# A change to a kernel

A Trainium2 kernel in raw Bass. Each change is traced through the code before it is run; then its result is given, and at the end why.

## The inputs

From the reference program:

~~~python
D_MODEL = 1024
BATCH = 1
SEQ = 256
DEPTH = 1
N_HEADS_A = 8
HEAD_DIM = 64
WIDTH_A = N_HEADS_A * HEAD_DIM
IDX_HEADS = 8
IDX_DIM = 64
TOPK_MAX = 256
N_HEADS_B = 8
WIDTH_B = N_HEADS_B * HEAD_DIM
N_BUCKETS = 32
MAX_DISTANCE = 128
PEER_HEADS = 8
N_KEYS = 128
N_EXPERTS = N_KEYS * N_KEYS
PEER_QDIM = 256
PEER_HALF = PEER_QDIM // 2
PEER_TOPK = 16
Q_BLOCK = 128
TOK_CHUNK = 128
EPS = 1e-6
IN_SPLIT_SIZES = (WIDTH_A, WIDTH_A, WIDTH_A,
                  IDX_HEADS * IDX_DIM, IDX_DIM, IDX_HEADS,
                  WIDTH_B, WIDTH_B, WIDTH_B,
                  D_MODEL, D_MODEL)
IN_WIDTH = 3 * WIDTH_A + IDX_HEADS * IDX_DIM + IDX_DIM + IDX_HEADS + 3 * WIDTH_B + 2 * D_MODEL
MEM_LEN = 256
CONV_CH = D_MODEL // 4
MOBA_WIDTH = D_MODEL // 2
N_MOBA_HEADS = MOBA_WIDTH // HEAD_DIM
GLA_WIDTH = D_MODEL // 4
N_GLA_HEADS = 4
GLA_DV = GLA_WIDTH // N_GLA_HEADS
GLA_DK = GLA_DV // 2
GLA_KEY_WIDTH = N_GLA_HEADS * GLA_DK
GLA_GATE_RANK = 16
GLA_CHUNK = 64
def setup_inputs(seed=0):
    out = dict(first_inputs(seed))
    for name, value in second_inputs(seed + 1).items():
        if name != "x":
            out[name + "_2"] = value
    return out
def setup_inputs(seed=0):
    import zlib
    import numpy as np
    out = dict(_drawn_inputs(seed))
    spreads = {}
    factors = {'b_ada': 3.869,
     'norm1_g': 3.13,
     'norm2_g': 2.907,
     'sc_conv_b_2': 6.102,
     'gla_b_gate_2': 8.0,
     'gla_norm_g_2': 4.015,
     'norm_xattn_g_2': 8.0,
     'norm_mem_g_2': 7.302,
     'ffn_conv_b_2': 23.552,
     'norm_ffn_g_2': 8.0}
    for name, (base, spread) in spreads.items():
        noise = np.random.default_rng([zlib.crc32(name.encode()), seed]).standard_normal(out[name].shape)
        drawn = base * np.exp(spread * noise) if base else spread * noise
        out[name] = __import__('jax').numpy.asarray(drawn.astype(out[name].dtype))
    for name, factor in factors.items():
        out[name] = (out[name] * factor).astype(out[name].dtype)
    return out
~~~

## The kernel

This version passes the check below. Parts that the changes do not touch are left out, as marked.

~~~python
import math
from contextlib import ExitStack
import numpy as np
import concourse.bass as bass
from concourse import mybir
from concourse.alu_op_type import AluOpType as ALU
ACT = mybir.ActivationFunctionType
F32 = mybir.dt.float32
U32 = mybir.dt.uint32
F32R = mybir.dt.float32r
BF16 = mybir.dt.bfloat16
AX = mybir.AxisListType.X
T = 256
# ... lines 14 to 52 left out
class Plan:
# ... lines 54 to 65 left out
        turn, last, uses = {}, {}, {}
# ... lines 67 to 77 left out
        last, at, hi, raw = {}, {}, 0, 0
        order, newest, before = {}, None, ()
# ... lines 80 to 120 left out
    def products(self, stages):
# ... lines 122 to 127 left out
        for s in stages:
# ... lines 129 to 144 left out
            elif s[0] == "end":
# ... lines 146 to 148 left out
            elif s[0] == "nat":
# ... lines 150 to 263 left out
def build(nc, A, out, scratch, x_kept):
    with ExitStack() as ctx:
        V, S, G, TE, SP = nc.vector, nc.scalar, nc.gpsimd, nc.tensor, nc.sync
# ... lines 267 to 276 left out
        xT = sb("xT", [128, 8, T])
        H_all = sb("H", [128, 16 + 16 * T], F32R)
        H = H_all[:, 16:16 + 16 * T].rearrange("p (z k t) -> p z k t", z=2, k=8)
        cst = sb("cst", [128, 768])
# ... lines 281 to 321 left out
        ident, ones, tri_gt = cst[:, 0:128], cst[:, 128:256], cst[:, 256:384]
        up_strict, bd64, iota = cst[:, 384:512], cst[:, 512:640], cst[:, 640:768]
# ... lines 324 to 351 left out
        t_row = [z[:, 0:512].rearrange("p (a i b) -> p a i b", a=2, b=2) for z in tb]
        t_gate = [z[:, 512:2048].rearrange("p (z a i b) -> p z a i b", z=3, a=2, b=2) for z in tb]
# ... lines 354 to 400 left out
        t_neg, t_p, t_e, t_r, t_g, t_abs, t_y, t_mm, t_out, t_cp = (
            sem(n) for n in ("t_neg", "t_p", "t_e", "t_r", "t_g", "t_abs", "t_y", "t_mm", "t_out", "t_cp"))
# ... lines 403 to 420 left out
        def unscaled(q):
            return (Ym, H, MH)[q - 3], 8 * (q - 3)
# ... lines 423 to 444 left out
        def tensor_program(t):
# ... lines 446 to 448 left out
            def mm(o, l, r, start, stop):
                return TE.matmul(o, l, r, start=start, stop=stop, skip_group_check=True)
            def mm3(o, l, r, start, stop):
                mm(o, l[0], r[0], start, False)
                mm(o, l[0], r[1], False, False)
                return mm(o, l[1], r[0], False, stop)
            def claim(b):
                if freed[b]:
                    t.wait_ge(*freed[b])
                return banks[b]
            def ada_total():
# ... lines 460 to 464 left out
                o = claim(b)
                t.wait_ge(ada_done, 8 * g)
                t.wait_ge(cst_in, 16)
                for j in range(8):
                    last = mm(o[:, j:j + 1], ada_acc[:, (g - 1) % 2, j * 128:(j + 1) * 128], ones[:, 0:1], True, True)
# ... lines 470 to 487 left out
            def lin(name, ncols, rhs, need, kt=8, conc=3, after_block=None, after_unit=None, both=False, order=range(8), alone=0, begin=0):
                left = n = 0
                for p in range(begin, ncols // 2):
                    b = None
                    if both and p == begin:
# ... lines 493 to 495 left out
                        for k, j in steps:
                            if j not in two:
                                two[j] = unit(name, conc)
                                claim(b)
# ... lines 500 to 509 left out
                    for j in range(2):
                        for k in range(kt):
# ... lines 512 to 514 left out
                            if b is None:
                                b = bank_of[name, p]
                                claim(b)
# ... lines 518 to 529 left out
            def lin_nat(name, lhs, need, width):
                b2 = [bank_of[name, 0], bank_of[name, 1]]
                kk = UNIT // width
                for c in range(8 // kk):
                    wh, wl = unit(name)
                    for b in b2:
                        claim(b)
# ... lines 537 to 545 left out
            def one(name, rhs, need, p=0):
                wh, wl = unit(name)
                b = bank_of[name, p]
                claim(b)
# ... lines 550 to 558 left out
            hk, hkt = of(H), of_t(H)
            def normed(i):
                return lambda k: t.wait_ge(n_lo, 8 * scaled_before(i) + k + 1)
            def sum_up(q, src, first, last):
                mm(banks[7][:, 0:T], ones, src, first, last).then_inc(sq_sum, 1)
            def total(q):
                claim(7)
# ... lines 566 to 572 left out
            def attend(att, need, need_v=None):
# ... lines 574 to 576 left out
                def scores(p):
                    two = (2 * p, 2 * p + 1)
                    for it in two:
                        claim(att_bank[i0 + it, "s"])
                    need()
                    for i in range(2):
                        for it in two:
# ... lines 584 to 587 left out
                            last = mm(banks[b][:, i * 256:i * 256 + W], att["q"][rows, h // 2, tt * 128:(tt + 1) * 128],
# ... lines 589 to 592 left out
                def turned(it):
# ... lines 594 to 597 left out
                    claim(b)
                    t.wait_ge(a_sc, 2 * (i0 + it + 1))
                    for i in range(2):
                        for k in range(nk):
                            last = TE.transpose(banks[b][:, i * 256 + k * 128:i * 256 + k * 128 + 128], L[:, i, k * 128:(k + 1) * 128], ident)
                    last.then_inc(a_tr, 1)
                    freed[b] = (a_pt, i0 + it + 1)
                def values(p):
                    two = (2 * p, 2 * p + 1)
                    nk = att["nk"](its[2 * p][1])
                    if p % 2 == 0:
                        for b in y_banks:
                            claim(b)
# ... lines 611 to 613 left out
                    for i in range(2):
                        for k in range(nk):
                            for it in two:
# ... lines 617 to 619 left out
                                last = mm(banks[y_banks[i]][64 * par:64 * par + 64, tt * 128:(tt + 1) * 128], vN[:, k, 64 * h:64 * h + 64],
# ... lines 621 to 646 left out
            def keep_busy(n):
                t.wait_ge(cst_in, 16)
                o = claim(5)
                for _ in range(n):
                    mm(o[:, 0:T], ident, cst[:, 0:T], True, True)
            def bias_tables(heads):
                for h in heads:
                    o = claim(bias_bank[h])
                    t.wait_ge(oh_in, 16)
                    t.wait_ge(b_rep, h + 1)
                    mm(o[:, 0:384], ohs[:, 512 + 128 * h:640 + 128 * h], ohs[:, 0:384], True, True).then_inc(b_mm, 1)
# ... lines 658 to 662 left out
            claim(7)
# ... lines 664 to 676 left out
            def index_steps():
                yield
                b = 3
                claim(b)
                t.wait_ge(*evac("w_ki", 0))
                for tt in range(2):
                    last = TE.transpose(banks[b][:, 128 * tt:128 * tt + 128], wk[:, 128 * tt:128 * tt + 128], ident)
                last.then_inc(wi_t, 1)
                freed[b] = (wi_v, 1)
                for tt in range(2):
                    W = 128 * (tt + 1)
                    for g in range(2):
                        for par in range(2):
                            claim(index_bank[2 * g + par])
                        t.wait_ge(*evac("w_qi", 1))
                        t.wait_ge(*evac("w_ki", 0))
                        for i in range(2):
                            for par in range(2):
                                rows, h, b = slice(64 * par, 64 * par + 64), par + 4 * g + 2 * i, index_bank[2 * g + par]
                                last = mm(banks[b][:, i * 256:i * 256 + W], qi3[rows, h // 2, tt * 128:(tt + 1) * 128], kiT[rows, 0:W], True, True)
# ... lines 697 to 706 left out
            def stick_steps():
                yield
                yield
                for w in range(2):
                    for i in range(4):
                        h = 4 * w + i
                        r = slice(64 * (h % 2), 64 * (h % 2) + 64)
                        o = claim(2 + i)
                        t.wait_ge(*evac("w_qb", 1))
                        t.wait_ge(*evac("w_kb", 1))
                        mm(o[:, 0:256], kb3[r, h // 2, 0:128], qb3[r, h // 2, :], True, True)
                        mm(o[:, 256:384], kb3[r, h // 2, 128:256], qb3[r, h // 2, 128:256], True, True).then_inc(k_qk, 1)
                        freed[2 + i] = (k_lm, h + 1)
                    for _ in range(6):
                        yield
                    for i in range(4):
                        h = 4 * w + i
                        z2 = zs[i][2]
                        o = claim(6 + i % 2)
                        t.wait_ge(k_m1, h + 1)
                        mm(o[:, 0:256], tri_gt, z2[:, 0:256], True, False)
                        mm(o[:, 128:256], ones, z2[:, 256:384], False, True)
                        mm(o[:, 256:384], tri_gt, z2[:, 256:384], False, True).then_inc(k_cum, 1)
                        freed[6 + i % 2] = (k_suf, h + 1)
                        if i % 2:
                            yield
                    yield
                    yield
                    for p in range(2):
                        yb = 6 + p
                        claim(yb)
                        for i in (2 * p, 2 * p + 1):
                            h = 4 * w + i
                            z1 = zs[i][1]
                            o = banks[yb][64 * (h % 2):64 * (h % 2) + 64, :]
                            t.wait_ge(k_m2, h + 1)
                            t.wait_ge(*evac("w_vb", 1))
                            mm(o[:, 0:256], vb3[:, 0, 64 * h:64 * h + 64], z1[:, 0:256], True, False)
                            mm(o[:, 128:256], vb3[:, 1, 64 * h:64 * h + 64], z1[:, 256:384], False, True).then_inc(k_av, 1)
                        freed[yb] = (k_yl, 2 * w + p + 1)
                        yield
            jobs.start(stick_steps())
            lin("w_qa", 4, hk, mh)
            lin("w_ka", 4, hk, mh)
            lin_nat("w_va", hkt, mh, 512)
            def need_a():
                t.wait_ge(*evac("w_qa", 1))
                t.wait_ge(*evac("w_ka", 1))
                t.wait_ge(*evac("w_va", 1))
            def attend_a():
                for _ in range(8):
                    yield
                yield from attend(ATT_A, need_a)
            jobs.start(attend_a())
            lin("w_g", 16, hk, mh)
            lin("w_pb", 8, of(Yb), lambda k: t.wait_ge(k_yl, k + 1), kt=4)
            jobs.finish()
            while U[st["pos"]][0] == "w_ada":
                ada_unit()
            lin("w_pa", 8, of(Ya), lambda k: t.wait_ge(a_yl, k + 1), kt=4)
            lin("w_o", 8, hk, lambda k: t.wait_ge(mg_lo, k // 2 + 1), both=True, alone=6)
            total(1)
            ada_total()
            keep_busy(3)
            def key_scores(c):
                yield
                o = claim(c % 2)
                t.wait_ge(*evac("w_pq", c))
                t.wait_ge(sk_in, 16)
                z = qh[c % 3]
                for tt in range(2):
                    for j in range(2):
                        last = mm(o[:, (2 * tt + j) * 128:(2 * tt + j + 1) * 128], z[:, j * T + tt * 128:j * T + (tt + 1) * 128],
                                  skt[:, (2 * c + j) * 128:(2 * c + j + 1) * 128], True, True)
                last.then_inc(pk_mm, 1)
                freed[c % 2] = (pk_s, c + 1)
            lin("w_pq", 16, hk, normed(1), both=True, after_block=lambda c: jobs.start(key_scores(c)))
            jobs.finish()
            def turn_routes(tt):
                o = claim(3)
                t.wait_ge(rt_f, 2 * tt + 2)
                TE.transpose(o[:, 256:384], cv2[:, tt, :], ident)
                TE.transpose(o[:, 0:128], cpf[:, tt, 0, :], ident)
                TE.transpose(o[:, 128:256], cpf[:, tt, 1, :], ident).then_inc(rt_p, 1)
                freed[3] = (rt_m, tt + 1)
            def spread_gates(g):
                o = claim(g % 3)
                t.wait_ge(t_g, g + 1)
                if rows_on_act(g):
                    t.wait_ge(t_y, rows_before(g + 1))
                if g >= 3:
                    t.wait_ge(t_cp, g - 2)
                for i in range(4):
                    a, b = divmod(i, 2)
                    for z in range(3):
# ... lines 802 to 807 stand in the diff
                if n == TB0 - 4:
                    turn_routes(1)
                if 0 <= n - TB0 < 64:
                    spread_gates(n - TB0)
            lin("u", 128, hk, normed(1), after_unit=beside_u)
            jobs.finish()
            for b in range(4):
                claim(b)
            t.wait_ge(t_cp, 64)
            for i in range(128):
                if i == 85:
                    total(2)
                wh, wl = unit("v")
                t.wait_ge(c_lo, i + 1)
                hi, lo = cf[i % 8]
                for tt in range(2):
                    for d in range(2):
                        ts_, ds_ = slice(tt * 128, (tt + 1) * 128), slice(d * 512, (d + 1) * 512)
                        last = mm3(banks[2 * tt + d][:, :], (hi[:, ts_], lo[:, ts_]), (wh[:, ds_], wl[:, ds_]), i == 0, i == 127)
                last.then_inc(pe_done, 1)
            for i in range(4):
                freed[i] = (fn_a, i // 2 + 1) if i % 2 else (fn_v, i // 2 + 1)
            def memory(k, tt):
                return tuple(MH[:, z, k, tt * 128:(tt + 1) * 128] for z in range(2))
            def memory_keys(name):
                t.wait_ge(n_lo, 8 * 2 + 8)
                b = bank_of[name, 0]
                wh, wl = unit(name)
                claim(b)
                for k in range(8):
                    last = mm3(banks[b][:, 0:T], (wh[:, k * 128:(k + 1) * 128], wl[:, k * 128:(k + 1) * 128]), (MH[:, 0, k, :], MH[:, 1, k, :]), k == 0, k == 7)
                    if k == 7:
                        last.then_inc(pe_done, 1)
                        freed[b] = evac(name, 0)
                    yield
            def memory_values():
                b = bank_of["w2_xv", 0]
                for c in range(2):
                    wh, wl = unit("w2_xv")
                    claim(b)
                    for ki in range(4):
                        k = 4 * c + ki
                        for tt in range(2):
                            last = mm3(banks[b][:, tt * 256:(tt + 1) * 256], memory(k, tt), (wh[:, ki * 256:(ki + 1) * 256], wl[:, ki * 256:(ki + 1) * 256]), k == 0 and tt == 0, k == 7)
                        if ki == 3:
                            last.then_inc(pe_done, 1)
                        if k == 7:
                            freed[b] = evac("w2_xv", 0)
                        yield
            def fill(work, n):
                for _ in range(n):
                    next(work, None)
            keys = memory_keys("w2_xk")
            fill(keys, 5)
            for d in range(4):
                b = bank_of["fn", d]
                o = claim(b)
                t.wait_ge(fn_a, 2)
                t.wait_ge(fn_v, 2)
                for j in range(2):
                    for tt in range(2):
                        c = 2 * d + j
                        last = TE.transpose(o[:, j * T + tt * 128:j * T + (tt + 1) * 128], fn[:, tt * 1024 + c * 128:tt * 1024 + (c + 1) * 128], ident)
                last.then_inc(fn_t, 1)
                freed[b] = evac("fn", d)
            fill(keys, 3)
            claim(3)
            t.wait_ge(gf_done, 8)
            def sum_gained(k):
                t.wait_ge(sq_done, 8 * 3 + k + 1)
                mm(banks[3][:, 0:T], gf2[:, k, :], square_at(3, k), k == 0, k == 7).then_inc(s2_sum, 1)
            b = bank_of["w2_mq", 0]
            two = [unit("w2_mq") for j in range(2)]
            claim(b)
            def first_units(k):
                t.wait_ge(un_lo, k + 1)
                for j, (wh, wl) in enumerate(two):
                    last = mm3(banks[b][:, j * T:(j + 1) * T], (wh[:, k * 128:(k + 1) * 128], wl[:, k * 128:(k + 1) * 128]),
                               (Ym[:, 0, k, :], Ym[:, 1, k, :]), k == 0 and j == 0, k == 7)
                    if k == 7:
# ... lines 888 to 895 left out
            claim(7)
            for i in range(4):
# ... lines 898 to 901 left out
                last = mm(banks[7][:, 0:T], ones, sq3[:, 4 + i, :], i == 0, i == 3)
# ... lines 903 to 917 left out
            def gla_steps():
# ... lines 919 to 922 left out
                o = claim(6)
# ... lines 924 to 926 left out
                for tt in range(2):
                    o_ = o[:, tt * 128:(tt + 1) * 128]
                    mm(o_, lrT[0:16, tt * 128:(tt + 1) * 128], gt[0:16, 1280:1408], True, False)
                    last = mm(o_, ones[0:1, :], gt[0:1, 1408:1536], False, True)
# ... lines 931 to 933 left out
                o = claim(7)
                t.wait_ge(gc_in, 16)
                t.wait_ge(g_v, GV["la"])
                for tt in range(2):
                    last = mm(o[:, tt * 128:(tt + 1) * 128], la[:, tt * 128:(tt + 1) * 128], tri64, True, True)
# ... lines 939 to 943 left out
                for h in range(4):
                    if h >= 2:
                        t.wait_ge(g_p, h + 1)
                    for tt in range(2):
                        c = 256 * (h // 2) + tt * 128
                        last = mm(banks[6 + h % 2][:, c:c + 128], en[32 * h:32 * h + 32, tt * 128:(tt + 1) * 128],
# ... lines 950 to 953 left out
                for tt in range(2):
                    last = TE.transpose(banks[6][:, tt * 128:(tt + 1) * 128], kend[:, tt * 128:(tt + 1) * 128], ident)
# ... lines 956 to 959 left out
                for c in range(3):
                    r = slice(64 * (c % 2), 64 * (c % 2) + 64)
                    o = banks[6][:, 0:256] if c == 1 else banks[7][:, 128 * c:128 * c + 256]
                    mm(o, keN[r, (c // 2) * 128:(c // 2) * 128 + 128], gv[r, (c // 2) * 256:(c // 2) * 256 + 256],
# ... lines 964 to 966 left out
                for pr in range(2):
                    t.wait_ge(g_v, GV["S"] + 4)
                    b = 6 + pr
                    for tt in range(2):
                        for j in range(2):
                            h = 2 * pr + j
                            t.wait_ge(g_g, 2 * h + 2)
                            mm(banks[b][64 * j:64 * j + 64, tt * 128:(tt + 1) * 128], gv[:, tt * 256 + 64 * h:tt * 256 + 64 * h + 64],
                               AT[:, h, tt, :], tt == 0, False)
                    for c in range(1, 4):
                        last = mm(banks[b][:, c * 64:(c + 1) * 64], St[:, c - 1, pr * 128:(pr + 1) * 128], eb[:, c * 64:(c + 1) * 64], False, True)
# ... lines 978 to 980 left out
                mm(banks[6][:, :], bd64, gt[:, 0:512], True, True).then_inc(g_p, 1)
# ... lines 982 to 991 left out
            def mixed(k):
                if k < 2:
                    t.wait_ge(cv_lo, 1)
                elif k < 6:
# ... lines 996 to 1019 left out
            for j in range(2):
                wh, wl = unit("w_up", 6)
                claim(b)
# ... lines 1023 to 1033 left out
            claim(b)
# ... lines 1035 to 1040 left out
        def scalar_program(s):
            jobs = Jobs()
            st = {"pos": 0}
            def splits():
                for m in P.hi_at[st["pos"]]:
# ... lines 1046 to 1050 left out
                    elif m >= XL0 and P.buf[m] >= 3:
# ... lines 1052 to 1078 left out
            def square(q, k, src):
# ... lines 1080 to 1084 left out
                if k >= 4:
                    if q == 0:
                        s.wait_ge(sq_sum, sums_before(q) + k - 3)
                    elif q == 3:
# ... lines 1089 to 1120 left out
            def hi_of(i):
                return MH[:, 0, :, :] if i == 2 else H[:, 0, :, :]
# ... lines 1123 to 1134 left out
            def attend(att, first_need):
# ... lines 1136 to 1167 left out
                for k in range(n + 4):
# ... lines 1169 to 1172 left out
                    elif 0 <= k - 2 < n:
# ... lines 1174 to 1185 left out
            S.dma_start(cst[:, :], A["cst"]).then_inc(cst_in, 16)
# ... lines 1187 to 1274 left out
            for c in range(4):
                unit("w_pa")
                s.wait_ge(mg_sum, c + 1)
                S.copy(flat(H[:, 0, 2 * c:2 * c + 2, :]), sg[:, c * 512:(c + 1) * 512]).then_inc(mg_hi, 1)
# ... lines 1279 to 1302 left out
            def place_rows(g):
                z = t_row[g % 3]
# ... lines 1305 to 1517 left out
        def vector_program(v):
# ... lines 1519 to 1591 left out
            def norm_steps(i, src, gain, shift=None):
                for j in range(8 if shift is None else 10):
# ... lines 1594 to 1598 left out
                    if shift is not None and j >= 2:
                        v.wait_ge(n_hi, 8 * scaled_before(i) + j - 1)
                        V.scalar_tensor_tensor(out=H[:, 1, j - 2, :], in0=rT[:, ROW[(j - 2) % 4], :], scalar=shift(j - 2),
                                               in1=H[:, 0, j - 2, :].bitcast(F32), op0=ALU.add, op1=ALU.subtract).then_inc(n_lo, 1)
# ... lines 1603 to 1711 left out
            for j in range(8):
                v.wait_ge(n_hi, j + 1)
                V.scalar_tensor_tensor(out=H[:, 1, j, :], in0=xs3[:, j, :], scalar=mod[:, j:j + 1],
                                       in1=H[:, 0, j, :].bitcast(F32), op0=ALU.add, op1=ALU.subtract).then_inc(n_lo, 1)
# ... lines 1716 to 1816 left out
            for c in range(4):
# ... lines 1818 to 1824 left out
                V.tensor_tensor(flat(H[:, 1, 2 * c:2 * c + 2, :]), g, flat(H[:, 0, 2 * c:2 * c + 2, :]).bitcast(F32), ALU.subtract).then_inc(mg_lo, 1)
# ... lines 1826 to 1961 left out
            def place_gates(g):
# ... lines 1963 to 1966 left out
                if not rows_on_act(g):
                    V.tensor_tensor(t_row[g % 3], cols2, of_four(gp[:, 1, :], g), ALU.is_equal).then_inc(t_r, 1)
                v.wait_ge(t_e, g + 1)
                for z in range(3):
                    ins = V.tensor_tensor(t_gate[g % 3][:, z, :, :, :], t_col[g % 2], of_four(gp[:, 2 + z, :], g), ALU.mult)
# ... lines 1972 to 2227 left out
        def gpsimd_program(g):
# ... lines 2229 to 2252 left out
            def norm_steps(i):
                for j in range(8):
                    tmp = rT[:, ROW[j % 4], :]
                    both = MH if i == 2 else H
# ... lines 2257 to 2353 left out
        def sync_program(y):
            for n, (name, j, where, kind) in enumerate(U):
                m = P.slot_prev[n]
                if m is not None:
                    if U[m][3] == "raw":
                        y.wait_ge(ada_done, P.raw_no[m])
                    elif P.lo_pool[m]:
# ... lines 2361 to 2393 left out
def constants():
    p = np.arange(128)
    f = np.float32
    cst = np.concatenate([
# ... lines 2398 to 2416 left out
    return cst, oh, gc, bmm
# ... lines 2418 to 2428 left out
def lay_out(i):
# ... lines 2430 to 2486 left out
    A["cst"], A["oh"], A["gcst"], A["bmm"] = constants()
# ... lines 2488 to 2505 left out
~~~

## The check

Each version is built for the chip and then run in the instruction-level simulator with its race detector on. The run must end, and the outputs must be finite and agree with the reference within bounds. A version can fail by a data race, a semaphore race, a deadlock, NaN or inf, wrong values, a read of memory that it has not written, or a refusal by the build. The simulator fills memory that was never written with NaN and refuses most reads of bytes that still belong to an earlier tile. The race detector takes semaphore waits and drains, with what follows from them, as order. Queue order serves between TensorE's matmuls and transposes, except in the row-tile case below; on another engine it does not order a compute instruction's write after an earlier compute instruction's read, whatever the distance. It also counts as data races, when nothing orders them, two engines on one PSUM bank and 32-partition quadrant, reads included; two matmuls from different row tiles of one tiling mode into one bank and quadrant; and two Pool instructions in which different Q7 cores both read or both write the same 16 partitions, the cores being counted from each operand's start partition. A wait on an engine's compute instruction covers its earlier compute instructions. Most reads of SBUF or PSUM bytes last written under another tensor's name are refused, padding included.

## Change 1, to the kernel above

~~~diff
--- before.py
+++ after.py
@@ -802,6 +802,13 @@
                         last = mm(o[:, i * 128:(i + 1) * 128], t_row[g % 3][:, a, :, b], t_gate[g % 3][:, z, a, :, b], z == 0, z == 2)
                 last.then_inc(t_mm, 1)
                 freed[g % 3] = (t_out, g + 1)
+                idle = claim(3)
+                if g % 4 == 1:
+                    mm(idle[:, 0:128], t_row[g % 3][:, 0, :, 0], t_gate[g % 3][:, 0, 0, :, 0], True, True)
+                elif g % 4 == 2:
+                    mm(idle[:, 0:T], H[:, 0, 0, 0:128], H[:, 0, 0, :], True, True)
+                elif g % 4 == 3:
+                    mm(idle[:, 0:128], ident, cst[:, 0:128], True, True)
             def beside_u(n):
                 if n == TB0 - 11:
                     turn_routes(0)
~~~

### Trace

1. One hunk, inside `spread_gates(g)` of the tensor program, after `freed[g % 3] = (t_out, g + 1)`. It adds `idle = claim(3)` on every call, and for g % 4 = 1, 2, 3 one matmul into bank 3: `t_row`/`t_gate` slot g % 3 into columns 0:128; `H[:, 0, 0, 0:128]` by `H[:, 0, 0, :]` into 0:256; `ident` by `cst[:, 0:128]` into 0:128. None of them increments a semaphore, and `freed[3]` is not altered.

2. Who owns bank 3 during these calls? `beside_u(n)` calls `turn_routes(0)` at n = TB0 - 11, `turn_routes(1)` at TB0 - 4, then `spread_gates(n - TB0)` for n = TB0 to TB0 + 63. `turn_routes(1)` leaves `freed[3] = (rt_m, 2)`. So `claim(3)` at g = 0 waits for `rt_m` ≥ 2, the reader of the routes being finished. This assumes that `lin("u", ...)` uses none of bank 3; its `bank_of` values are in left-out lines. `spread_gates` itself uses banks 0, 1, 2, and the expert accumulators start only later with `for b in range(4): claim(b)`. The "u" blocks therefore probably sit in banks 4 to 7.

3. Can the wait on `rt_m` ≥ 2 lock? The vector engine must raise it before it can place gates: `place_gates` uses `gp`, which derives from the turned routes, and `t_wait t_g >= g + 1` precedes the claim. So `rt_m` at 2 is probably met already; the wait adds no cycle.

4. Does the g % 4 = 1 matmul race with the refill of the slot? It reads `t_row[g % 3]` and `t_gate[g % 3]`, slot 1 for g = 1. The last ordinary matmul carries `last.then_inc(t_mm, 1)`, and that increment comes before the added matmul. The writers of the slot for g + 3 = 4 are `V.tensor_tensor(t_row[g % 3], ...)` (or the ScalarE `place_rows`) and `V.tensor_tensor(t_gate[g % 3][:, z, ...], ...)`. They need to know that the readers of group 1 are done.

5. Which wait gives them that? The lines 1963 to 1966 of `place_gates` and the waits of `place_rows` are left out. The semaphore that says the tensor engine has read group g is `t_mm`, the only one that `spread_gates` raises. A wait of `t_mm` ≥ g - 2 for g = 4 means ≥ 2, which is met by group 1's last ordinary matmul. The added matmul follows that increment and is covered only by a later increment on the engine, such as group 2's `t_mm` = 3.

6. Could some other wait cover it? For g = 4, the vector engine might have waited for `t_mm` ≥ 3 through an output evacuation of group 2. Evacuation is signalled as `t_out`, with `t_cp` after it; `spread_gates` waits `t_cp >= g - 2` for bank-independent reasons, so at g = 3 it needs only copy 1. The evacuator's engine is not printed. Rows are split between engines by `rows_on_act`, gates are on VectorE. If the writer had run its own evacuation of group 2 before placing group 4, the added read would be covered; a triple buffer is meant to run ahead, and nothing printed shows that.

7. Does the added matmul read the right data, at least? Group 1 has waited `t_g` ≥ 2 and, for ScalarE rows, `t_y`, both before the ordinary matmuls. `t_row[..][:, 0, :, 0]` is [128, 128] with step 2, the same form as the ordinary operand, and `t_gate[..][:, 0, 0, :, 0]` likewise. Shapes and dtypes are those of `last = mm(...)` with a = b = z = 0.

8. Does the g % 4 = 2 matmul race? `H` is F32R on both sides, [128, 128] by [128, 256], fitting 256 columns. During "u", `hk` reads H as norm 1, guarded by `normed(1)`, and the unit loop has already passed n_lo for k = 0. H's bytes are next written by `coef(i)`, whose buffers `cf` lie over `H_all`; it waits for `t_out` ≥ 64, raised behind `t_mm` = 64, which comes later on this engine than the last such read. That read closes.

9. Does the g % 4 = 3 matmul? `ident` and `cst[:, 0:128]` are constants, `cst_in` long since waited for. `keep_busy` uses the same pair. It closes.

10. Bank 3 afterwards: "v" opens its group with `i == 0` as start and the same engine's queue order holds, all full-array tiles, so the idle products are overwritten. No other engine reads bank 3 in between, as `rt_m` has reached 2.

11. The weight falls on the g % 4 = 1 read: a TensorE read of slot g % 3 after the `t_mm` increment that releases that slot, against VectorE or ScalarE rewriting it for g + 3. A data race is the forecast; the remaining doubt is an unseen wait, such as an evacuation on the same writer, that reaches past group g.

Verdict before the run: it fails with a data race (chance of passing: 30 in 100).

### Result

The version failed with a data race.

~~~text
RaceCondition: Single-core race (core 0)
WRITE(xT) without proper synchronization with prior op READ(xT) which is PE instruction #3427, but this WRITE is only synchronized with PE instructions through #3426.
Prior Instruction I-4801 :  PE Matmult out=[dt.float32@bank3_set:[[512, 128], [1, 128]]] in=[dt.bfloat16@xT_set+512:[[4096, 128], [2, 128]], dt.bfloat16@xT_set:[[4096, 128], [2, 128]]] start_tensor_calc=True stop_tensor_calc=True tile_size=(128, 128) tile_position=(0, 0) 
Current Instruction I-13730 : DVE TensorTensor wait:S[t_e]>=5 out=[dt.bfloat16@xT_set+512:[[4096, 128], [1, 512]]] in=[dt.bfloat16@rt_set:[[1536, 128], [1, 512]], dt.bfloat16@cpw_set+528:[[1280, 128], [2, 2], [0, 128], [1, 2]]] op=AluOpType.mult 
~~~

## Trying a fix

Steps 4, 5 and 11 found it: PE #3427 is group 1's added read of `t_row`/`t_gate`, beyond #3426, which carries `t_mm` = 2; the DVE write waiting `t_e` ≥ 5 is group 4's refill. Here the increment can sit on the slot's last reader.

~~~diff
--- before.py
+++ after.py
@@ -791,5 +791,5 @@
                 freed[3] = (rt_m, tt + 1)
             def spread_gates(g):
-                o = claim(g % 3)
+                o, idle = claim(g % 3), claim(3)
                 t.wait_ge(t_g, g + 1)
                 if rows_on_act(g):
@@ -801,10 +801,9 @@
                     for z in range(3):
                         last = mm(o[:, i * 128:(i + 1) * 128], t_row[g % 3][:, a, :, b], t_gate[g % 3][:, z, a, :, b], z == 0, z == 2)
+                if g % 4 == 1:
+                    last = mm(idle[:, 0:128], t_row[g % 3][:, 0, :, 0], t_gate[g % 3][:, 0, 0, :, 0], True, True)
                 last.then_inc(t_mm, 1)
                 freed[g % 3] = (t_out, g + 1)
-                idle = claim(3)
-                if g % 4 == 1:
-                    mm(idle[:, 0:128], t_row[g % 3][:, 0, :, 0], t_gate[g % 3][:, 0, 0, :, 0], True, True)
-                elif g % 4 == 2:
+                if g % 4 == 2:
                     mm(idle[:, 0:T], H[:, 0, 0, 0:128], H[:, 0, 0, :], True, True)
                 elif g % 4 == 3:
~~~

The increment now sits on the added matmul when g % 4 = 1, so the writers' wait covers both reads of the slot; it is still raised once per group, so all counts stand. The claim of bank 3 moves ahead of the group's products, and `rt_m` does not need them. What remains is a hidden conflict over bank 3 or `H` in left-out lines, which looks unlikely, since `turn_routes` already uses that bank between the same units. Chance of passing: 92 in 100.

The patched version passed the check.

The run confirms that the refill is now ordered behind the added read; the patched version was not run on a chip. It is a cure: all three products stay, with one `t_mm` increment per group, and only `claim(3)` comes earlier. That `rt_m` does not need the products rests on left-out lines. "Both reads of the slot" should be twelve ordinary products and the added one; "between the same units" is false, as `turn_routes` runs at TB0 - 11 and TB0 - 4, before them.

## Why change 1 failed

An increment on a compute instruction covers that instruction and the earlier compute instructions on that engine, so a slot's release belongs on its last reader or on a later compute instruction or drain of that engine. The rule comes from the check's text and its message, and the Trainium skill's page "PSUM — Partial Sum Buffer" agrees that an increment fires on its instruction's completion. Before the change no product of the group followed the increment. The overlap could also occur on a chip, but there it would spoil only an unused product, which "v" overwrites.

The trace in hindsight. Steps 4 and 5 hold and decided it: slot 1 serves both g = 1 and g = 4, and a count of 2 is met before the added read. The wait itself stands in left-out lines; the message confirms that the cover ends one PE instruction short. It also settles the doubt of step 6: no other wait of the writer reached past group 1's increment. That step's "bank-independent reasons" is unsupported: `t_cp` ≥ g - 2 is the count of group g - 3, the previous user of bank g % 3. The bank 3 ownership in step 2 rested on left-out `bank_of` values. The patched version keeps `claim(3)` and all three products and passes, which bears out the conclusions of steps 3 and 8 to 10 as far as the simulator goes. Step 9 is wrong in a detail: `keep_busy` multiplies `ident` by `cst[:, 0:T]`, 256 columns, not by `cst[:, 0:128]`.

To carry over. When a matmul that reads a rotating SBUF slot is added behind existing ones, check that the increment releasing the slot sits on the last reader or on a later compute instruction or drain of that engine, even if the product itself is never used.
